# A change to a kernel

A Trainium2 kernel in raw Bass. Each change is traced through the code before it is run; then its result is given, and at the end why.

## The inputs

From the reference program:

~~~python
D_MODEL = 1024
BATCH = 1
SEQ = 1024
DEPTH = 2
DEC_BATCH = 1
DEC_SEQ = 32
PAST_LEN = 1024
CHUNK = 64
QBLOCK = 128
D_MIX = D_MODEL
M_HEADS = 8
M_DK = 64
M_DV = 64
M_WIDTH = M_HEADS * M_DV
A_HEADS = 8
NOPE_DIM = 64
ROPE_DIM = 32
V_DIM = 64
A_WIDTH = A_HEADS * V_DIM
Q_RANK = 256
KV_RANK = 256
ROPE_THETA = 10000.0
D_FF = -(-8 * D_MODEL // (3 * 256)) * 256
RMS_EPS = 1e-6
F_BIAS_INIT = 3.0
ATTN_SCALE = (NOPE_DIM + ROPE_DIM) ** -0.5
IN_SIZES = (M_HEADS * M_DK, M_HEADS * M_DK, M_WIDTH, M_WIDTH, 2 * M_HEADS, Q_RANK, KV_RANK, ROPE_DIM)
D_IN = 2 * M_HEADS * M_DK + 2 * M_WIDTH + 2 * M_HEADS + Q_RANK + KV_RANK + ROPE_DIM
kernel_name = "hymba_mlstm_mla_streaming_step"
_drawn_inputs = setup_inputs
def setup_inputs(seed: int = 0) -> dict:
    key = jax.random.key(seed)
    ks = jax.random.split(key, 24)
    f32 = jnp.float32
    def nrm(k, shape, scale):
        return jax.random.normal(k, shape, f32) * scale
    def gain(k, shape):
        return 1.0 + 0.05 * jax.random.normal(k, shape, f32)
    b_gates = jnp.concatenate([nrm(ks[8], (DEPTH, M_HEADS), 0.1),
                               F_BIAS_INIT + nrm(ks[9], (DEPTH, M_HEADS), 0.5)], axis=-1)
    return {
        "x_prompt": nrm(ks[0], (BATCH, SEQ, D_MODEL), 1.0),
        "x_sample": nrm(ks[1], (DEC_BATCH, DEC_SEQ, D_MODEL), 1.0),
        "cache_ckv": nrm(ks[2], (DEPTH, DEC_BATCH, PAST_LEN, KV_RANK), 1.0),
        "cache_krope": nrm(ks[3], (DEPTH, DEC_BATCH, PAST_LEN, ROPE_DIM), 1.0),
        "state_mlstm_C": nrm(ks[4], (DEPTH, DEC_BATCH, M_HEADS, M_DK, M_DV), 0.5),
        "state_mlstm_n": nrm(ks[5], (DEPTH, DEC_BATCH, M_HEADS, M_DK), 0.5),
        "state_mlstm_m": nrm(ks[6], (DEPTH, DEC_BATCH, M_HEADS), 1.0),
        "g_pre_mix": gain(ks[10], (DEPTH, D_MODEL)),
        "g_post_mix": gain(ks[11], (DEPTH, D_MODEL)),
        "g_pre_ffn": gain(ks[12], (DEPTH, D_MODEL)),
        "g_post_ffn": gain(ks[13], (DEPTH, D_MODEL)),
        "w_in": nrm(ks[7], (DEPTH, D_MODEL, D_IN), D_MODEL ** -0.5),
        "b_gates": b_gates,
        "g_mlstm_head": gain(ks[14], (DEPTH, M_WIDTH)),
        "g_q_norm": gain(ks[15], (DEPTH, Q_RANK)),
        "w_uq": nrm(ks[16], (DEPTH, Q_RANK, A_HEADS * (NOPE_DIM + ROPE_DIM)), Q_RANK ** -0.5),
        "g_kv_norm": gain(ks[17], (DEPTH, KV_RANK)),
        "w_ukv": nrm(ks[18], (DEPTH, KV_RANK, A_HEADS * (NOPE_DIM + V_DIM)), KV_RANK ** -0.5),
        "w_out": nrm(ks[19], (DEPTH, D_MIX, D_MODEL), D_MIX ** -0.5),
        "w_ffn_in": nrm(ks[20], (DEPTH, D_MODEL, 2 * D_FF), D_MODEL ** -0.5),
        "w_ffn_out": nrm(ks[21], (DEPTH, D_FF, D_MODEL), D_FF ** -0.5),
    }
def setup_inputs(seed=0):
    import zlib
    import numpy as np
    out = dict(_drawn_inputs(seed))
    spreads = {}
    factors = {'g_q_norm': 4.183}
    for name, (base, spread) in spreads.items():
        noise = np.random.default_rng([zlib.crc32(name.encode()), seed]).standard_normal(out[name].shape)
        drawn = base * np.exp(spread * noise) if base else spread * noise
        out[name] = jnp.asarray(drawn.astype(out[name].dtype))
    for name, factor in factors.items():
        out[name] = (out[name] * factor).astype(out[name].dtype)
    return out
~~~

## The kernel

This version passes the check below. Parts that the changes do not touch are left out, as marked.

~~~python
from contextlib import ExitStack
import concourse.bass as bass
from concourse import mybir
F32 = mybir.dt.float32
F32R = mybir.dt.float32r
ALU = mybir.AluOpType
ACT = mybir.ActivationFunctionType
AX = mybir.AxisListType.X
P = 128
D = 1024
KT = D // P
SEQ, DEC, PAST = 1024, 32, 1024
T = SEQ + DEC
NG = 3
TG = T // NG
LAYERS = 2
HEADS, HD = 8, 64
PAIRS = HEADS // 2
ROPE = 32
RANK = 256
DFF = 2816
FT = DFF // P
FG = FT // 2
CH = 9
TP = CH * P
CG = 3
KEYS = T + PAST
HB = HD + 1
SLAB = 1024
BANK = 512
EPS = 1e-6
SCALE = float(96) ** -0.5
NEG = -1e30
COL_Q, COL_K, COL_V, COL_O, COL_G = 0, 512, 1024, 1536, 2048
COL_CQ, COL_CKV, COL_KR = 2064, 2320, 2576
SLOT_PAIRS, SLOT_LATENT = (1, 0), (9, 8)
SLOT_HEADS, SLOT_OUT, SLOT_FFN = (11, 10), (15, 10), (19, 14)
RAW_USES = (52, 47)
SPLIT_USES = (41, 36, 22)
FFN_STEPS = ((1, 14), (2, 0), (0, 20), (1, 15), (2, 1), (0, 21))
FFN_LAST = ((1, 34), (2, 20), (0, 40), (1, 35), (2, 21))
PLAIN_0 = 47
SET_PAIRS, SET_OUT, SET_FFN = 1, (21, 0), (25, 4)
SET_USES = (91, 70)
TILES = 161
TILE_PAIRS, TILE_LATENT, TILE_OUT, TILE_FFN = 1, 17, 21, 29
NORMS = 6
SUMS = 4 * (KT - 1)
BLOCKS = []
for _kt in range(SEQ // P):
    if _kt * P < 512:
        BLOCKS.append((_kt, _kt * P, 512))
    BLOCKS.append((_kt, max(512, _kt * P), SEQ))
NB = len(BLOCKS)
MAX_BLOCKS = [(_i, _k, min(_k + BANK, (_i + 1) * P)) for _i in range(SEQ // P) for _k in range(0, (_i + 1) * P, BANK)]
NM = len(MAX_BLOCKS)
PREPARE = {1: ("q",), 3: ("kv0",), 4: ("kv1",), 5: ("v",), 6: ("sample",), 8: ("max0",), 9: ("max1",), 10: ("max2",), 11: ("max3",),
           12: ("mrow", "turn"), 13: ("out",)}
STAGES = ("q", "kv0", "kv1", "v", "sample", "max0", "max1", "max2", "max3", "mrow", "turn", "out")
def encoder_step(nc, a, o):
    with ExitStack() as ctx:
        def sb(name, cols, dt=F32, rows=P):
            return ctx.enter_context(nc.sbuf_tensor(name, [rows, cols], dt))
        def sem(name):
            return ctx.enter_context(nc.semaphore(name))
        X = sb("residual", KT * T)
        Y = sb("branch", KT * T)
        HH, HL = sb("act_hi", KT * T, F32R), sb("act_lo", KT * T, F32R)
        RH, RL = sb("small_hi", 3 * SLAB + 64, F32R), sb("small_lo", 3 * SLAB + 64, F32R)
        RAW = sb("slab_raw", 2 * SLAB)
        SH, SL = sb("slab_hi", 2 * SLAB, F32R), sb("slab_lo", 2 * SLAB, F32R)
        W2 = sb("work", 2 * T)
        SS = sb("sum_squares", T)
        RS = sb("rstd", T)
        N4 = sb("gates_by_token", CH * 32)
        UROW = sb("b_minus_m", TP, rows=8)
        IDN = sb("identity", P)
        ONES = sb("ones", P)
        CM = sb("causal", P)
        CONST = sb("constants", 2)
        BM = sb("pair_mask", 2 * HB)
        GN = sb("gains", LAYERS * 4 * KT)
        GM = sb("gain_mlstm", LAYERS * PAIRS)
        GC = sb("gain_latent", LAYERS * 4)
        BG = sb("gate_bias", LAYERS * 3, rows=8)
        SEL = sb("pair_select", PAIRS * P, rows=8)
        DEC_ALL = sb("decay_by_pair", PAIRS * CH)
        SMALL = sb("small", 64)
        PS = ctx.enter_context(nc.psum_tensor("acc", [P, 8 * BANK], F32))
        x_spill = nc.dram_tensor("x_spill", [P, KT * T], F32, kind="Internal").ap()
        def bank(b, w, rows=(0, P), off=0):
            return PS[rows[0]:rows[1], b * BANK + off:b * BANK + off + w]
        def pset(s, rows=(0, P)):
            return PS[rows[0]:rows[1], 3 * s * BANK:3 * (s + 1) * BANK].rearrange("p (n c) -> p n c", n=3)[:, :, 0:TG]
        def by(ap, n):
            return ap.rearrange("p (n c) -> p n c", n=n)
        def slab_parts(slot, c0, c1):
            if slot == 2:
                return RH[:, 2 * T + c0:2 * T + c1], RL[:, 2 * T + c0:2 * T + c1]
            return SH[:, slot * SLAB + c0:slot * SLAB + c1], SL[:, slot * SLAB + c0:slot * SLAB + c1]
        def xt(k):
            return X[:, k * T:(k + 1) * T]
        def yt(k):
            return Y[:, k * T:(k + 1) * T]
        QT, KTT, VT, OM = X[:, 0:TP], X[:, TP:2 * TP], X[:, 2 * TP:3 * TP], X[:, 3 * TP:3 * TP + T]
        KW = X[:, 4 * TP:5 * TP]
        VX = X[:, 5 * TP:5 * TP + CH * 2 * HB]
        C0 = 5 * TP + CH * 2 * HB
        CS = X[:, C0:C0 + 11 * 2 * HB]
        def cs(c, rows=(0, P), cols=(0, 2 * HB)):
            return X[rows[0]:rows[1], C0 + c * 2 * HB + cols[0]:C0 + c * 2 * HB + cols[1]]
        def gt(i, c0=0, c1=TP):
            return X[0:8, i * TP + c0:i * TP + c1]
        G4 = 5 * TP
        QTS = (QT, Y[:, 4 * T:4 * T + TP])
        KTS = (KTT, Y[:, 4 * T + TP:4 * T + 2 * TP])
        OMS = (OM, RS)
        PTG = (W2[:, 0:6 * P], Y[:, 4 * T + 2 * TP:4 * T + 2 * TP + 6 * P])
        WT = W2[:, 6 * P:12 * P]
        T1, UM = W2[:, 12 * P:12 * P + 3 * 2 * HB], Y[0:8, 7 * T:7 * T + 6 * P]
        HBUF, SQ = SS[:, 0:3 * P], SS[:, 3 * P:6 * P]
        CQ, CKV, KTO = 0, 2 * T, 2 * T + 2 * KEYS
        VO, PO = SEQ, 2 * SEQ
        QF, VTF, VS = 0, T, T + KEYS
        PF = VS + 17 * HD
        KRF, TRIG = 5280, 7360
        CACHE, STAGE = 4 * T, 4 * T + 8 * 288
        KRRAW = 7 * T
        KH, KL = (HH[:, KTO:KTO + SEQ], SH[:, SLAB:2 * SLAB]), (HL[:, KTO:KTO + SEQ], SL[:, SLAB:2 * SLAB])
        QH, QL = (RH[:, 0:SEQ], HH[:, KTO + SEQ:KTO + 2 * SEQ]), (RL[:, 0:SEQ], HL[:, KTO + SEQ:KTO + 2 * SEQ])
        KF = X[:, KRF:KRF + KEYS]
        PTS = RS[:, 0:9 * DEC]
# ... lines 133 to 139 left out
        emptied = [sem("set_emptied0"), sem("set_emptied1")]
        x_ready, x_spilled, x_back = sem("x_ready"), sem("x_spilled"), sem("x_back")
        in_turned, in_taken = sem("in_turned"), sem("in_taken")
        sq_ready, sq_added = sem("sq_ready"), sem("sq_added")
        csq_ready, csq_added = sem("csq_ready"), sem("csq_added")
        ms_ready, rs_ready = sem("ms_ready"), sem("rs_ready")
        scaled, hi_ready, h_ready = sem("scaled"), sem("hi_ready"), sem("h_ready")
        f_ready, softplus_ready, args_ready = sem("f_ready"), sem("softplus_ready"), sem("args_ready")
        gate_exps, gate_turned, gates_ready = sem("gate_exps"), sem("gate_turned"), sem("gates_ready")
        m_stored = sem("m_stored")
# ... lines 150 to 172 left out
        mid_ready = sem("mid_ready")
        mix_hi, mix_ready = sem("mix_hi"), sem("mix_ready")
        silu_ready, ff_ready = sem("silu_ready"), sem("ff_ready")
        y_zeroed = sem("y_zeroed")
        out_turned, out_staged = sem("out_turned"), sem("out_staged")
        out_stored = sem("out_stored")
        CONSTS = 16 * 26
        block = ctx.enter_context(nc.Block())
        @block.sync
        def _(sp):
            w_in = a["w_in"].rearrange("l (k p) c -> l p k c", p=P)
            w_fi = a["w_ffn_in"].rearrange("l (k p) c -> l p k c", p=P)
            w_o = a["w_out"].rearrange("l (k p) c -> l p k c", p=P)
            w_uq = a["w_uq"].rearrange("l (k p) (h c) -> l p k h c", p=P, h=HEADS)
            w_ukv = a["w_ukv"].rearrange("l (k p) c -> l p k c", p=P)
            def slab(l, slot, use, source):
                sp.wait_ge(raw_free[slot], l * RAW_USES[slot] + use + 1)
                dst = RAW[:, slot * SLAB:(slot + 1) * SLAB]
                if len(source.shape) == 4:
                    dst, source = dst.rearrange("p (k c) -> p k c", k=KT), source.rearrange("l p k c -> (l p) k c")
                sp.dma_start(dst, source).then_inc(raw_landed[slot], 16)
            with sp.Fori(0, LAYERS) as l:
                one = bass.ds(l, 1)
                sp.wait_ge(raw_free[0], l * RAW_USES[0] + 1)
                g = RAW[:, 0:SLAB].rearrange("p (k c) -> p k c", k=KT)
                for dst, src, n in ((0, COL_G, 8), (32, COL_G + 8, 8), (64, COL_KR, 32), (96, COL_KR + 16, 16), (112, COL_KR, 16)):
                    sp.dma_start(g[:, :, dst:dst + n], w_in[one, :, :, src:src + n].rearrange("l p k c -> (l p) k c")).then_inc(gate_raw_landed, 16)
                with sp.Fori(0, PAIRS) as p:
                    for i, col in enumerate((COL_Q, COL_K, COL_V, COL_O)):
                        slab(l, i % 2, SLOT_PAIRS[i % 2] + 2 * p + i // 2, w_in[one, :, :, bass.ds(p * P + col, P)])
                for i in range(4):
                    slab(l, i % 2, SLOT_LATENT[i % 2] + i // 2, w_in[one, :, :, COL_CQ + i * P:COL_CQ + (i + 1) * P])
                with sp.Fori(0, PAIRS) as p:
                    sp.wait_ge(raw_free[0], l * RAW_USES[0] + SLOT_HEADS[0] + p + 1)
                    hs = RAW[:, 0:SLAB].rearrange("p (k c) -> p k c", k=2)
                    for h in range(2):
                        b = h * 256
                        for dst, src, n in ((0, 0, 96), (96, 80, 16), (112, 64, 16)):
                            sp.dma_start(hs[:, :, b + dst:b + dst + n],
                                         w_uq[one, :, :, bass.ds(2 * p + h, 1), src:src + n].rearrange("l p k h c -> (l p) k (h c)"))\
                              .then_inc(head_raw_landed, 16)
                        sp.dma_start(hs[:, :, b + 128:b + 256],
                                     w_ukv[one, :, :, bass.ds(p * 256 + h * 128, 128)].rearrange("l p k c -> (l p) k c")).then_inc(head_raw_landed, 16)
                with sp.Fori(0, KT // 2) as m:
                    for i in range(2):
                        slab(l, i, SLOT_OUT[i] + m, w_o[one, :, :, bass.ds(m * 256 + i * P, P)])
                def ffn_in(slot, use, tile, up):
                    slab(l, slot, use, w_fi[one, :, :, bass.ds(tile * P + up * DFF, P)])
                def ffn_out(slot, use, tile):
                    slab(l, slot, use, a["w_ffn_out"][one, bass.ds(tile * P, P), :].rearrange("l p c -> (l p) c"))
                u0, u1 = SLOT_FFN
                ffn_in(0, u0, 0, 0)
                with sp.Fori(0, FG - 1) as g_:
                    ffn_in(1, u1 + 3 * g_, 2 * g_, 1)
                    ffn_in(0, u0 + 1 + 3 * g_, 2 * g_ + 1, 0)
                    ffn_in(1, u1 + 1 + 3 * g_, 2 * g_ + 1, 1)
                    ffn_in(0, u0 + 2 + 3 * g_, 2 * g_ + 2, 0)
                    ffn_out(1, u1 + 2 + 3 * g_, 2 * g_)
                    ffn_out(0, u0 + 3 + 3 * g_, 2 * g_ + 1)
                n = 3 * (FG - 1)
                ffn_in(1, u1 + n, FT - 2, 1)
                ffn_in(0, u0 + 1 + n, FT - 1, 0)
                ffn_in(1, u1 + 1 + n, FT - 1, 1)
                ffn_out(0, u0 + 2 + n, FT - 2)
                ffn_out(1, u1 + 2 + n, FT - 1)
        @block.gpsimd
        def _(pool):
            for s in range(2):
                pool.memset(RAW[:, s * SLAB:(s + 1) * SLAB], 0.0).then_inc(raw_free[s], 1)
            pool.wait_ge(const_loaded, CONSTS)
            def split(l, slot, use, landed, count, to=None, to_use=None):
                to, to_use = (slot, use) if to is None else (to, to_use)
                pool.wait_ge(landed, count)
                pool.wait_ge(slab_free[to], l * SPLIT_USES[to] + to_use + 1)
                raw = RAW[:, slot * SLAB:(slot + 1) * SLAB]
                hi, lo = slab_parts(to, 0, SLAB)
                pool.tensor_tensor(hi, raw, ONES[:, 0:1].broadcast_to([P, SLAB]), ALU.mult)
                pool.drain()
                pool.tensor_tensor(lo, raw, hi, ALU.subtract).then_inc(slab_ready[to], 1)
                pool.drain().then_inc(raw_free[slot], 1)
            def plain_split(l, slot, use, skipped=0, to=None, to_use=None):
                per_layer = PLAIN_0 if slot == 0 else RAW_USES[1]
                split(l, slot, use, raw_landed[slot], (l * per_layer + use - skipped + 1) * 16, to, to_use)
            with pool.Fori(0, LAYERS) as l:
                split(l, 0, 0, gate_raw_landed, (l + 1) * 16 * 5)
                with pool.Fori(0, PAIRS) as p:
                    for i in range(4):
                        plain_split(l, i % 2, SLOT_PAIRS[i % 2] + 2 * p + i // 2, 1 - i % 2)
                for i in range(4):
                    plain_split(l, i % 2, SLOT_LATENT[i % 2] + i // 2, 1 - i % 2)
                def head_slab(p):
                    split(l, 0, SLOT_HEADS[0] + p, head_raw_landed, (l * PAIRS + p + 1) * 16 * 8)
                def lo_parts(p, h):
                    hd = (l * PAIRS + p) * 2 + h
                    pool.wait_ge(qhi_ready, hd + 1)
                    pool.tensor_tensor(QL[h][0:96], X[0:96, QF:QF + SEQ], QH[h][0:96], ALU.subtract).then_inc(q_split, 1)
                    pool.wait_ge(khi_ready, hd + 1)
                    pool.tensor_tensor(KL[h][0:64], KF[0:64, 0:SEQ], KH[h][0:64], ALU.subtract).then_inc(k_split, 1)
                head_slab(0)
                lo_parts(0, 0)
                with pool.Fori(0, PAIRS - 1) as p:
                    lo_parts(p, 1)
                    head_slab(p + 1)
                    lo_parts(p + 1, 0)
                lo_parts(PAIRS - 1, 1)
                with pool.Fori(0, KT // 2) as m:
                    for i in range(2):
                        plain_split(l, i, SLOT_OUT[i] + m, 5 if i == 0 else 0)
                u0, u1 = SLOT_FFN
                plain_split(l, 0, u0, 5, 0, u0)
                with pool.Fori(0, FG - 1) as g:
                    for i in range(6):
                        slot = (i + 1) % 2
                        to, use = FFN_STEPS[i]
                        plain_split(l, slot, (u1 if slot else u0 + 1) + 3 * g + i // 2, 0 if slot else 5, to, use + 2 * g)
                for i, (to, use) in enumerate(FFN_LAST):
                    slot = (i + 1) % 2
                    plain_split(l, slot, (u1 if slot else u0 + 1) + 3 * (FG - 1) + i // 2, 0 if slot else 5, to, use)
        @block.tensor
        def _(pe):
            def three(out, wh, wl, xh, xl, first, last):
                pe.matmul(out, wh, xh, start=first, stop=False)
                pe.matmul(out, wl, xh, start=False, stop=False)
                return pe.matmul(out, wh, xl, start=False, stop=last)
            def wait_slab(l, slot, use):
                pe.wait_ge(slab_ready[slot], l * SPLIT_USES[slot] + use + 1)
            def wait_set(l, s, use):
                pe.wait_ge(emptied[s], l * SET_USES[s] + use + 1)
            def product_step(l, slot, slot_use, s, set_use, k, frees=()):
                frees = list(frees)
                if k == 0:
                    wait_slab(l, slot, slot_use)
                    wait_set(l, s, set_use)
                wh, wl = slab_parts(slot, k * P, (k + 1) * P)
                for n in range(NG):
                    x = slice(k * T + n * TG, k * T + (n + 1) * TG)
                    out = bank(3 * s + n, TG)
                    mm = pe.matmul(out, wh, HH[:, x], start=k == 0, stop=False)
                    if k == 0 and frees:
                        mm.then_inc(slab_free[frees.pop(0)], 1)
                    pe.matmul(out, wl, HH[:, x], start=False, stop=False)
                    mm = pe.matmul(out, wh, HL[:, x], start=False, stop=k == KT - 1)
                return mm
            def product(l, slot, slot_use, s, set_use, frees=(), ready=None):
                for k in range(KT):
                    if ready is not None:
                        ready(k)
                    mm = product_step(l, slot, slot_use, s, set_use, k, frees)
                return mm
            def mean_square(l, i, summed, count):
                pe.wait_ge(summed, count)
                for n in range(NG):
                    mm = pe.matmul(bank(n, TG), ONES[:, :], SS[:, n * TG:(n + 1) * TG], start=True, stop=True)
                mm.then_inc(ms_ready, 1)
# ... lines 327 to 335 left out
                mm.then_inc(in_turned, 1)
            pe.wait_ge(in_taken, CH)
            with pe.Fori(0, LAYERS) as l:
                mean_square(l, 0, sq_added, l * SUMS + KT - 1)
                mm = product(l, 0, 0, 0, 0, ready=lambda k: pe.wait_ge(h_ready, l * 2 * KT + k + 1))
                mm.then_inc(tile_done, 1)
                pe.drain().then_inc(slab_free[0], 1)
                pe.wait_ge(gate_exps, l * 4 + 4)
# ... lines 344 to 348 left out
                def fill(p, a, b):
                    for t in range(a, b):
                        i, k = t // KT, t % KT
                        mm = product_step(l, i % 2, SLOT_PAIRS[i % 2] + 2 * p + i // 2, 0, SET_PAIRS + 4 * p + i, k,
                                          frees=(1 - i % 2,) if i else ())
                        if k == KT - 1:
                            mm.then_inc(tile_done, 1)
# ... lines 356 to 376 left out
                    def u_rows(g):
                        pe.wait_ge(um_ready, u * 3 + g + 1)
                        for h in range(2):
                            mm = pe.matmul(bank(3 + h, 3 * P), ONES[0:8, :], UM[0:8, h * 384:(h + 1) * 384], start=True, stop=True)
                        mm.then_inc(u_ready, 1)
# ... lines 382 to 571 left out
                with pe.Fori(0, KT // 2) as m:
                    product(l, 0, SLOT_OUT[0] + m, 0, SET_OUT[0] + m, ready=lambda k: pe.wait_ge(mix_ready, l * KT + k + 1)).then_inc(tile_done, 1)
                    product(l, 1, SLOT_OUT[1] + m, 1, SET_OUT[1] + m, frees=(0,)).then_inc(tile_done, 1)
                    pe.drain().then_inc(slab_free[1], 1)
                mean_square(l, 3, sq_added, l * SUMS + 2 * (KT - 1))
                mean_square(l, 4, sq_added, l * SUMS + 3 * (KT - 1))
                def inner(step, s, set_use, frees, ready=None):
                    slot, use = step
                    product(l, slot, use, s, set_use, frees, ready).then_inc(tile_done, 1)
                def outer(g, slots, s0, set_uses, frees):
                    for slot, use in slots:
                        wait_slab(l, slot, use)
                    pe.wait_ge(ff_ready, (l * FG + g + 1) * 2)
                    for m in range(KT):
                        s = (s0 + m) % 2
                        wait_set(l, s, set_uses[s] + m // 2)
                        for j in range(2):
                            wh, wl = slab_parts(slots[j][0], m * P, (m + 1) * P)
                            for n in range(NG):
                                x = slice(j * T + n * TG, j * T + (n + 1) * TG)
                                out = bank(3 * s + n, TG)
                                mm = pe.matmul(out, wh, RH[:, x], start=j == 0, stop=False)
                                if m == j == n == 0:
                                    mm.then_inc(slab_free[frees], 1)
                                pe.matmul(out, wl, RH[:, x], start=False, stop=False)
                                mm = pe.matmul(out, wh, RL[:, x], start=False, stop=j == 1)
                        mm.then_inc(tile_done, 1)
                    for slot, _ in slots:
                        pe.drain().then_inc(slab_free[slot], 1)
                s0, s1 = SET_FFN
                inner((0, SLOT_FFN[0]), 0, s0, (), lambda k: pe.wait_ge(h_ready, l * 2 * KT + KT + k + 1))
                pe.drain().then_inc(slab_free[0], 1)
                with pe.Fori(0, FG - 1) as g:
                    step = [(slot, use + 2 * g) for slot, use in FFN_STEPS]
# ... lines 606 to 612 left out
                inner(FFN_LAST[1], 0, s0 + 1 + n6, (1,))
                inner(FFN_LAST[2], 1, s1 + 1 + n6, (2,))
                outer(FG - 1, FFN_LAST[3:5], 0, (s0 + 2 + n6, s1 + 2 + n6), 0)
                mean_square(l, 5, sq_added, l * SUMS + 4 * (KT - 1))
            pe.wait_ge(x_ready, LAYERS + 1)
            for c in range(CH):
                w = P if c < CH - 1 else DEC
                if c >= 4:
# ... lines 621 to 623 left out
                mm.then_inc(out_turned, 1)
        @block.scalar
        def _(act):
            def squares(l, i, src):
                for k in range(KT):
                    if k >= 2:
                        act.wait_ge(sq_added, l * SUMS + i * (KT - 1) + max(k - 2, 1))
                    act.activation(W2[:, (k % 2) * T:(k % 2 + 1) * T], src(k), ACT.Square).then_inc(sq_ready, 1)
            def rstd(l, i, width):
                act.wait_ge(ms_ready, l * NORMS + i + 1)
                act.activation(by(RS[:, :], 3), pset(0), ACT.Ln, bias=CONST[:, 0:1], scale=1.0 / width)
                act.drain()
                act.activation(RS[:, :], RS[:, :], ACT.Exp, scale=-0.5).then_inc(rs_ready, 1)
            def hi_of_h(l, i):
                for k in range(KT):
                    act.wait_ge(scaled, l * 2 * KT + i * KT + k + 1)
                    act.activation(HH[:, k * T:(k + 1) * T], W2[:, (k % 2) * T:(k % 2 + 1) * T], ACT.Copy).then_inc(hi_ready, 1)
            act.dma_start(IDN[:, :], a["identity"]).then_inc(const_loaded, 16)
            act.dma_start(CM[:, :], a["causal"]).then_inc(const_loaded, 16)
            act.dma_start(BM[:, :], a["pair_mask"]).then_inc(const_loaded, 16)
# ... lines 644 to 668 left out
            act.wait_ge(const_loaded, CONSTS)
            with act.Fori(0, LAYERS) as l:
                one = bass.ds(l, 1)
                act.wait_ge(x_ready, l + 1)
                act.dma_start(x_spill, X[:, :]).then_inc(x_spilled, 16)
                squares(l, 0, xt)
                rstd(l, 0, D)
                hi_of_h(l, 0)
                act.wait_ge(f_ready, l + 1)
# ... lines 678 to 689 left out
                def fill(p, par, a, b):
                    for i in range(a // KT, b // KT):
                        act.wait_ge(tile_done, l * TILES + TILE_PAIRS + 4 * p + i + 1)
                        if isinstance(p, int) and p == PAIRS:
                            dst, func, scale = X[:, i * T:(i + 1) * T], ACT.Copy, 1.0
                        else:
                            dst, func, scale = ((QTS[par], ACT.Copy, 1.0), (KTS[par], ACT.Copy, HD ** -0.5), (VT, ACT.Copy, 1.0),
                                                (OMS[par], ACT.Sigmoid, 1.0))[i]
                        act.activation(by(dst[:, 0:T], 3), pset(0), func, scale=scale).then_inc(emptied[0], 1)
# ... lines 699 to 807 left out
                def finish(p, h):
                    act.wait_ge(pv_done, ((l * PAIRS + p) * 2 + h + 1) * NB)
                    act.activation(W2[0:64, 0:SEQ], PS[64:128, 6 * BANK:8 * BANK], ACT.Ln)
                    act.drain()
                    act.activation(W2[0:64, 0:SEQ], W2[0:64, 0:SEQ], ACT.Exp, scale=-1.0).then_inc(rden_ready, 1)
# ... lines 813 to 849 left out
                act.dma_start(X[:, :], x_spill).then_inc(x_back, 16)
                for k in range(KT):
                    act.activation(HH[:, k * T:(k + 1) * T], yt(k), ACT.Copy).then_inc(mix_hi, 1)
                for s in range(2):
                    act.wait_ge(emptied[s], l * SET_USES[s] + SET_FFN[s] + 1)
                squares(l, 1, yt)
                rstd(l, 3, D)
                act.wait_ge(x_ready, l + 1)
                act.wait_ge(mid_ready, l + 1)
                squares(l, 2, xt)
                rstd(l, 4, D)
                hi_of_h(l, 1)
                act.wait_ge(h_ready, (l + 1) * 2 * KT)
                act.wait_ge(tile_done, l * TILES + TILE_FFN + 1)
                act.activation(by(W2[:, 0:T], 3), pset(0), ACT.Silu).then_inc(emptied[0], 1)
                with act.Fori(0, FG - 1) as g:
                    base = l * TILES + TILE_FFN + 12 * g
# ... lines 867 to 869 left out
                    act.wait_ge(tile_done, base + 5)
                    act.activation(by(W2[:, 0:T], 3), pset(0), ACT.Silu).then_inc(emptied[0], 1)
                act.wait_ge(tile_done, l * TILES + TILE_FFN + 12 * (FG - 1) + 3)
                act.wait_ge(ff_ready, (l * FG + FG - 1) * 2 + 1)
                act.activation(by(W2[:, T:2 * T], 3), pset(0), ACT.Silu).then_inc(emptied[0], 1)
                for s in range(2):
                    act.wait_ge(emptied[s], (l + 1) * SET_USES[s] + 1)
                squares(l, 3, yt)
                rstd(l, 5, D)
            for c in range(CH):
                act.wait_ge(out_staged, c + 1)
# ... lines 881 to 885 left out
            act.wait_ge(m_stored, 32 * LAYERS)
            act.wait_ge(state_stored, 16 + 128 * PAIRS * LAYERS)
            for s in range(3):
                act.wait_ge(nat_stored[s], 32 * 3 * LAYERS)
        @block.vector
        def _(dve):
            def add_squares(l, i):
                for k in range(1, KT):
                    if k > 1:
                        dve.drain()
                    dve.wait_ge(sq_ready, (l * 4 + i) * KT + k + 1)
                    dve.tensor_tensor(SS[:, :], W2[:, 0:T] if k == 1 else SS[:, :], W2[:, (k % 2) * T:(k % 2 + 1) * T], ALU.add)\
                       .then_inc(sq_added, 1)
            def normed(l, i, norm):
                dve.wait_ge(rs_ready, l * NORMS + norm + 1)
                gain = 0 if i == 0 else 2
                def lo(k):
                    dve.wait_ge(hi_ready, l * 2 * KT + i * KT + k + 1)
                    dve.tensor_tensor(HL[:, k * T:(k + 1) * T], W2[:, (k % 2) * T:(k % 2 + 1) * T], HH[:, k * T:(k + 1) * T], ALU.subtract)\
                       .then_inc(h_ready, 1)
                for k in range(KT):
                    if k >= 2:
                        dve.drain()
                    dve.scalar_tensor_tensor(out=W2[:, (k % 2) * T:(k % 2 + 1) * T], in0=xt(k),
                                             scalar=GN[:, bass.ds((l * 4 + gain) * KT + k, 1)], in1=RS[:, :], op0=ALU.mult, op1=ALU.mult)\
                       .then_inc(scaled, 1)
                    if k >= 1:
                        dve.drain()
                        lo(k - 1)
                dve.drain()
                lo(KT - 1)
            def residual(l, norm, gain, signal):
                dve.wait_ge(rs_ready, l * NORMS + norm + 1)
                for k in range(KT):
                    dve.scalar_tensor_tensor(out=yt(k), in0=yt(k), scalar=GN[:, bass.ds((l * 4 + gain) * KT + k, 1)], in1=RS[:, :],
                                             op0=ALU.mult, op1=ALU.mult)
                    dve.drain()
                    x = dve.tensor_tensor(xt(k), xt(k), yt(k), ALU.add)
                x.then_inc(signal, 1)
            for s in range(2):
                dve.memset(SH[:, s * SLAB:(s + 1) * SLAB].bitcast(F32), 0.0).then_inc(slab_free[s], 1)
                dve.memset(RS[:, 32 + 8 * s:40 + 8 * s], 0.0).then_inc(emptied[s], 1)
            dve.memset(RH[:, 2 * T:2 * T + SLAB].bitcast(F32), 0.0).then_inc(slab_free[2], 1)
            dve.memset(RS[:, 0:8], 0.0).then_inc(mout_done, 1)
# ... lines 930 to 932 left out
            for c in range(CH):
                w = P if c < CH - 1 else DEC
                dve.wait_ge(in_turned, c + 1)
                src = PS[:, 2 * (c % 4) * BANK:2 * (c % 4 + 1) * BANK].rearrange("p (k c) -> p k c", k=KT)[:, :, 0:w]
                dve.tensor_copy(X[:, :].rearrange("p (k c) -> p k c", k=KT)[:, :, c * P:c * P + w], src).then_inc(in_taken, 1)
            dve.drain()
            dve.memset(RS[:, 24:32], 0.0).then_inc(x_ready, 1)
            with dve.Fori(0, LAYERS) as l:
                add_squares(l, 0)
                normed(l, 0, 0)
                bias = lambda i: BG[:, bass.ds(l * 3 + i, 1)]
                g3 = lambda i: by(gt(i, 0, T), 3)
# ... lines 945 to 1001 left out
                    def per_token(q, c0, c1, inner):
                        cols = N4[:, :].rearrange("p (c j) -> p c j", c=CH)[:, c0:c1, ds(2 * p + 8 * q, 2)]
                        return cols.unsqueeze(3).broadcast_to([P, c1 - c0, 2, inner])
# ... lines 1005 to 1011 left out
                    def u_rows(g):
                        for h in range(2):
                            m = dve.tensor_scalar(UM[0:8, h * 384:(h + 1) * 384], UROW[:, g * 384:(g + 1) * 384],
                                                  IDN[0:8, ds(2 * p + h, 1)], None, ALU.mult)
                        m.then_inc(um_ready, 1)
                    def exponents(g):
                        dve.wait_ge(u_ready, u * 3 + g + 1)
                        dve.tensor_tensor(PTG[g % 2].rearrange("p (h c t) -> p h c t", h=2, c=3),
                                          PS[:, 3 * BANK:5 * BANK].rearrange("p (h r) -> p h r", h=2)[:, :, 0:384].rearrange("p h (c t) -> p h c t", c=3),
                                          CM[:, :].unsqueeze(1).unsqueeze(1).broadcast_to([P, 2, 3, P]), ALU.add).then_inc(dm_ready, 1)
# ... lines 1022 to 1180 left out
                def finish(p, h):
                    dve.wait_ge(rden_ready, (l * PAIRS + p) * 2 + h + 1)
                    col = (4 + p) * T
                    out = Y[64 * h:64 * h + 64, col:col + SEQ] if isinstance(p, int) else Y[64 * h:64 * h + 64, bass.ds(col, SEQ)]
                    dve.tensor_tensor(out, PS[0:64, 6 * BANK:8 * BANK], W2[0:64, 0:SEQ], ALU.mult).then_inc(prompt_out, 1)
# ... lines 1186 to 1218 left out
                for k in range(KT):
                    dve.wait_ge(mix_hi, l * KT + k + 1)
                    dve.tensor_tensor(HL[:, k * T:(k + 1) * T], yt(k), HH[:, k * T:(k + 1) * T], ALU.subtract).then_inc(mix_ready, 1)
                with dve.Fori(0, KT // 2) as m:
                    for i in range(2):
                        dve.wait_ge(tile_done, l * TILES + TILE_OUT + 2 * m + i + 1)
                        dve.tensor_copy(by(Y[:, bass.ds((2 * m + i) * T, T)], 3), pset(i)).then_inc(emptied[i], 1)
                add_squares(l, 1)
                dve.wait_ge(x_back, (l + 1) * 16)
                residual(l, 3, 1, mid_ready)
                dve.drain()
                add_squares(l, 2)
                normed(l, 1, 4)
                dve.memset(Y[:, :], 0.0).then_inc(y_zeroed, 1)
                def inner(g, j, tile, gate_emptied):
                    w, f = slice(j * T, (j + 1) * T), slice(j * T, (j + 1) * T)
                    dve.wait_ge(tile_done, tile + 1)
                    dve.wait_ge(emptied[0], gate_emptied)
                    dve.tensor_tensor(by(W2[:, w], 3), pset(1), by(W2[:, w], 3), ALU.mult).then_inc(emptied[1], 1)
                    dve.drain()
                    dve.tensor_copy(RH[:, f], W2[:, w])
                    dve.drain()
                    dve.tensor_tensor(RL[:, f], W2[:, w], RH[:, f], ALU.subtract).then_inc(ff_ready, 1)
                def outer(tile, s0):
                    for m in range(KT):
                        s = (s0 + m) % 2
                        dve.wait_ge(tile_done, tile + m + 1)
                        dve.tensor_tensor(by(yt(m), 3), pset(s), by(yt(m), 3), ALU.add).then_inc(emptied[s], 1)
                base0 = l * SET_USES[0] + SET_FFN[0] + 1
                with dve.Fori(0, FG - 1) as g:
                    tile = l * TILES + TILE_FFN + 12 * g
                    inner(g, 0, tile + 1, base0 + 6 * g + 1)
                    inner(g, 1, tile + 3, base0 + 6 * g + 2)
                    outer(tile + 5, 1)
                tile = l * TILES + TILE_FFN + 12 * (FG - 1)
                inner(FG - 1, 0, tile + 1, base0 + 6 * (FG - 1) + 1)
                inner(FG - 1, 1, tile + 3, base0 + 6 * (FG - 1) + 2)
                outer(tile + 4, 0)
                dve.drain()
                add_squares(l, 3)
                residual(l, 5, 3, x_ready)
                dve.drain()
            for c in range(CH):
# ... lines 1262 to 1266 left out
_INS = ['x_prompt', 'x_sample', 'cache_ckv', 'cache_krope', 'state_mlstm_C', 'state_mlstm_n', 'state_mlstm_m',
        'g_pre_mix', 'g_post_mix', 'g_pre_ffn', 'g_post_ffn', 'w_in', 'b_gates', 'g_mlstm_head',
        'g_q_norm', 'w_uq', 'g_kv_norm', 'w_ukv', 'w_out', 'w_ffn_in', 'w_ffn_out']
_OUTS = [('y_prompt', (1, SEQ, D)), ('y_sample', (1, DEC, D)),
# ... lines 1271 to 1274 left out
def shape_constants():
# ... lines 1276 to 1288 left out
    return {
# ... lines 1290 to 1293 left out
        "constants": np.tile(np.array([[EPS, 1.0]], np.float32), (P, 1)),
# ... lines 1295 to 1298 left out
def kernel(**inputs):
# ... lines 1300 to 1304 left out
    for name, value in [(n, inputs[n]) for n in _INS] + list(shape_constants().items()):
        v = _np.ascontiguousarray(value)
        arrays[f"in_{name}"] = v
        a[name] = nc.dram_tensor(f"in_{name}", v.shape, mybir.dt.from_np(v.dtype), kind="ExternalInput").ap()
    for name, shape in _OUTS:
        o[name] = nc.dram_tensor(f"out_{name}", shape, F32, kind="ExternalOutput").ap()
# ... lines 1311 to 1314 left out
~~~

## The check

Each version is built for the chip and then run in the instruction-level simulator with its race detector on. The run must end, and the outputs must be finite and agree with the reference within bounds. A version can fail by a data race, a semaphore race, a deadlock, NaN or inf, wrong values, a read of memory that it has not written, or a refusal by the build. The simulator fills memory that was never written with NaN and refuses most reads of bytes that still belong to an earlier tile. The race detector takes semaphore waits and drains, with what follows from them, as order. Queue order serves between TensorE's matmuls and transposes, except in the row-tile case below; on another engine it does not order a compute instruction's write after an earlier compute instruction's read, whatever the distance. It also counts as data races, when nothing orders them, two engines on one PSUM bank and 32-partition quadrant, reads included; two matmuls from different row tiles of one tiling mode into one bank and quadrant; and two Pool instructions in which different Q7 cores both read or both write the same 16 partitions, the cores being counted from each operand's start partition. A wait on an engine's compute instruction covers its earlier compute instructions. Most reads of SBUF or PSUM bytes last written under another tensor's name are refused, padding included.

## Change 1, to the kernel above

~~~diff
--- before.py
+++ after.py
@@ -45,7 +45,10 @@
 TILES = 161
 TILE_PAIRS, TILE_LATENT, TILE_OUT, TILE_FFN = 1, 17, 21, 29
 NORMS = 6
-SUMS = 4 * (KT - 1)
+SUMS = 2 * (KT - 1) + 2 * KT
+SUMS_OF = (0, KT - 1, 2 * KT - 1, 3 * KT - 2, SUMS)
+LO_POOL = (1, 3, 5)
+LO_DVE = (0, 2, 4, 6, 7)
 BLOCKS = []
 for _kt in range(SEQ // P):
     if _kt * P < 512:
@@ -143,7 +146,7 @@
         sq_ready, sq_added = sem("sq_ready"), sem("sq_added")
         csq_ready, csq_added = sem("csq_ready"), sem("csq_added")
         ms_ready, rs_ready = sem("ms_ready"), sem("rs_ready")
-        scaled, hi_ready, h_ready = sem("scaled"), sem("hi_ready"), sem("h_ready")
+        scaled, hi_ready, h_ready, h_ready_pool = sem("scaled"), sem("hi_ready"), sem("h_ready"), sem("h_ready_pool")
         f_ready, softplus_ready, args_ready = sem("f_ready"), sem("softplus_ready"), sem("args_ready")
         gate_exps, gate_turned, gates_ready = sem("gate_exps"), sem("gate_turned"), sem("gates_ready")
         m_stored = sem("m_stored")
@@ -173,7 +176,6 @@
         mid_ready = sem("mid_ready")
         mix_hi, mix_ready = sem("mix_hi"), sem("mix_ready")
         silu_ready, ff_ready = sem("silu_ready"), sem("ff_ready")
-        y_zeroed = sem("y_zeroed")
         out_turned, out_staged = sem("out_turned"), sem("out_staged")
         out_stored = sem("out_stored")
         CONSTS = 16 * 26
@@ -253,8 +255,19 @@
             def plain_split(l, slot, use, skipped=0, to=None, to_use=None):
                 per_layer = PLAIN_0 if slot == 0 else RAW_USES[1]
                 split(l, slot, use, raw_landed[slot], (l * per_layer + use - skipped + 1) * 16, to, to_use)
+            def before_norm(l, i):
+                for k in range(1, KT):
+                    if k > 1:
+                        pool.drain()
+                    pool.wait_ge(sq_ready, (l * 4 + 2 * i) * KT + k + 1)
+                    pool.tensor_tensor(SS[:, :], W2[:, 0:T] if k == 1 else SS[:, :], W2[:, (k % 2) * T:(k % 2 + 1) * T], ALU.add)\
+                        .then_inc(sq_added, 1)
+                for k in LO_POOL:
+                    pool.wait_ge(hi_ready, (l * 2 + i) * KT + k + 1)
+                    pool.tensor_tensor(HL[:, k * T:(k + 1) * T], yt(k), HH[:, k * T:(k + 1) * T], ALU.subtract).then_inc(h_ready_pool, 1)
             with pool.Fori(0, LAYERS) as l:
                 split(l, 0, 0, gate_raw_landed, (l + 1) * 16 * 5)
+                before_norm(l, 0)
                 with pool.Fori(0, PAIRS) as p:
                     for i in range(4):
                         plain_split(l, i % 2, SLOT_PAIRS[i % 2] + 2 * p + i // 2, 1 - i % 2)
@@ -280,6 +293,7 @@
                         plain_split(l, i, SLOT_OUT[i] + m, 5 if i == 0 else 0)
                 u0, u1 = SLOT_FFN
                 plain_split(l, 0, u0, 5, 0, u0)
+                before_norm(l, 1)
                 with pool.Fori(0, FG - 1) as g:
                     for i in range(6):
                         slot = (i + 1) % 2
@@ -319,6 +333,13 @@
                         ready(k)
                     mm = product_step(l, slot, slot_use, s, set_use, k, frees)
                 return mm
+            def h_tile(l, i):
+                def wait(k):
+                    if k in LO_POOL:
+                        pe.wait_ge(h_ready_pool, (l * 2 + i) * len(LO_POOL) + LO_POOL.index(k) + 1)
+                    else:
+                        pe.wait_ge(h_ready, (l * 2 + i) * len(LO_DVE) + LO_DVE.index(k) + 1)
+                return wait
             def mean_square(l, i, summed, count):
                 pe.wait_ge(summed, count)
                 for n in range(NG):
@@ -336,8 +357,8 @@
                 mm.then_inc(in_turned, 1)
             pe.wait_ge(in_taken, CH)
             with pe.Fori(0, LAYERS) as l:
-                mean_square(l, 0, sq_added, l * SUMS + KT - 1)
-                mm = product(l, 0, 0, 0, 0, ready=lambda k: pe.wait_ge(h_ready, l * 2 * KT + k + 1))
+                mean_square(l, 0, sq_added, l * SUMS + SUMS_OF[1])
+                mm = product(l, 0, 0, 0, 0, ready=h_tile(l, 0))
                 mm.then_inc(tile_done, 1)
                 pe.drain().then_inc(slab_free[0], 1)
                 pe.wait_ge(gate_exps, l * 4 + 4)
@@ -573,8 +594,8 @@
                     product(l, 0, SLOT_OUT[0] + m, 0, SET_OUT[0] + m, ready=lambda k: pe.wait_ge(mix_ready, l * KT + k + 1)).then_inc(tile_done, 1)
                     product(l, 1, SLOT_OUT[1] + m, 1, SET_OUT[1] + m, frees=(0,)).then_inc(tile_done, 1)
                     pe.drain().then_inc(slab_free[1], 1)
-                mean_square(l, 3, sq_added, l * SUMS + 2 * (KT - 1))
-                mean_square(l, 4, sq_added, l * SUMS + 3 * (KT - 1))
+                mean_square(l, 3, sq_added, l * SUMS + SUMS_OF[2])
+                mean_square(l, 4, sq_added, l * SUMS + SUMS_OF[3])
                 def inner(step, s, set_use, frees, ready=None):
                     slot, use = step
                     product(l, slot, use, s, set_use, frees, ready).then_inc(tile_done, 1)
@@ -599,7 +620,7 @@
                     for slot, _ in slots:
                         pe.drain().then_inc(slab_free[slot], 1)
                 s0, s1 = SET_FFN
-                inner((0, SLOT_FFN[0]), 0, s0, (), lambda k: pe.wait_ge(h_ready, l * 2 * KT + KT + k + 1))
+                inner((0, SLOT_FFN[0]), 0, s0, (), h_tile(l, 1))
                 pe.drain().then_inc(slab_free[0], 1)
                 with pe.Fori(0, FG - 1) as g:
                     step = [(slot, use + 2 * g) for slot, use in FFN_STEPS]
@@ -613,8 +634,8 @@
                 inner(FFN_LAST[1], 0, s0 + 1 + n6, (1,))
                 inner(FFN_LAST[2], 1, s1 + 1 + n6, (2,))
                 outer(FG - 1, FFN_LAST[3:5], 0, (s0 + 2 + n6, s1 + 2 + n6), 0)
-                mean_square(l, 5, sq_added, l * SUMS + 4 * (KT - 1))
-            pe.wait_ge(x_ready, LAYERS + 1)
+                mean_square(l, 5, sq_added, l * SUMS + SUMS_OF[4])
+            pe.wait_ge(x_ready, (LAYERS + 1) * KT)
             for c in range(CH):
                 w = P if c < CH - 1 else DEC
                 if c >= 4:
@@ -624,11 +645,14 @@
                 mm.then_inc(out_turned, 1)
         @block.scalar
         def _(act):
-            def squares(l, i, src):
+            def square(l, i, k, src):
+                act.activation(W2[:, (k % 2) * T:(k % 2 + 1) * T], src, ACT.Square).then_inc(sq_ready, 1)
+            def squares_of_x(l, i, ready):
                 for k in range(KT):
+                    act.wait_ge(ready, l * KT + k + 1)
                     if k >= 2:
-                        act.wait_ge(sq_added, l * SUMS + i * (KT - 1) + max(k - 2, 1))
-                    act.activation(W2[:, (k % 2) * T:(k % 2 + 1) * T], src(k), ACT.Square).then_inc(sq_ready, 1)
+                        act.wait_ge(sq_added, l * SUMS + SUMS_OF[i] + max(k - 2, 1))
+                    square(l, i, k, xt(k))
             def rstd(l, i, width):
                 act.wait_ge(ms_ready, l * NORMS + i + 1)
                 act.activation(by(RS[:, :], 3), pset(0), ACT.Ln, bias=CONST[:, 0:1], scale=1.0 / width)
@@ -637,7 +661,7 @@
             def hi_of_h(l, i):
                 for k in range(KT):
                     act.wait_ge(scaled, l * 2 * KT + i * KT + k + 1)
-                    act.activation(HH[:, k * T:(k + 1) * T], W2[:, (k % 2) * T:(k % 2 + 1) * T], ACT.Copy).then_inc(hi_ready, 1)
+                    act.activation(HH[:, k * T:(k + 1) * T], yt(k), ACT.Copy).then_inc(hi_ready, 1)
             act.dma_start(IDN[:, :], a["identity"]).then_inc(const_loaded, 16)
             act.dma_start(CM[:, :], a["causal"]).then_inc(const_loaded, 16)
             act.dma_start(BM[:, :], a["pair_mask"]).then_inc(const_loaded, 16)
@@ -669,9 +693,9 @@
             act.wait_ge(const_loaded, CONSTS)
             with act.Fori(0, LAYERS) as l:
                 one = bass.ds(l, 1)
-                act.wait_ge(x_ready, l + 1)
+                act.preload_act_table_set("natural_log_exp_and_others")
+                squares_of_x(l, 0, x_ready)
                 act.dma_start(x_spill, X[:, :]).then_inc(x_spilled, 16)
-                squares(l, 0, xt)
                 rstd(l, 0, D)
                 hi_of_h(l, 0)
                 act.wait_ge(f_ready, l + 1)
@@ -850,16 +874,15 @@
                 act.dma_start(X[:, :], x_spill).then_inc(x_back, 16)
                 for k in range(KT):
                     act.activation(HH[:, k * T:(k + 1) * T], yt(k), ACT.Copy).then_inc(mix_hi, 1)
-                for s in range(2):
-                    act.wait_ge(emptied[s], l * SET_USES[s] + SET_FFN[s] + 1)
-                squares(l, 1, yt)
+                with act.Fori(0, KT // 2) as m:
+                    for i in range(2):
+                        act.wait_ge(emptied[i], l * SET_USES[i] + SET_OUT[i] + m + 2)
+                        act.wait_ge(sq_added, l * SUMS + SUMS_OF[1] + 2 * m + i - 1)
+                        square(l, 1, i, Y[:, bass.ds((2 * m + i) * T, T)])
                 rstd(l, 3, D)
-                act.wait_ge(x_ready, l + 1)
-                act.wait_ge(mid_ready, l + 1)
-                squares(l, 2, xt)
+                squares_of_x(l, 2, mid_ready)
                 rstd(l, 4, D)
                 hi_of_h(l, 1)
-                act.wait_ge(h_ready, (l + 1) * 2 * KT)
                 act.wait_ge(tile_done, l * TILES + TILE_FFN + 1)
                 act.activation(by(W2[:, 0:T], 3), pset(0), ACT.Silu).then_inc(emptied[0], 1)
                 with act.Fori(0, FG - 1) as g:
@@ -872,9 +895,12 @@
                 act.wait_ge(tile_done, l * TILES + TILE_FFN + 12 * (FG - 1) + 3)
                 act.wait_ge(ff_ready, (l * FG + FG - 1) * 2 + 1)
                 act.activation(by(W2[:, T:2 * T], 3), pset(0), ACT.Silu).then_inc(emptied[0], 1)
-                for s in range(2):
-                    act.wait_ge(emptied[s], (l + 1) * SET_USES[s] + 1)
-                squares(l, 3, yt)
+                act.preload_act_table_set("natural_log_exp_and_others")
+                for m in range(KT):
+                    s = m % 2
+                    act.wait_ge(emptied[s], (l + 1) * SET_USES[s] + 1 - (KT // 2 - 1 - m // 2))
+                    act.wait_ge(sq_added, l * SUMS + SUMS_OF[3] + max(m - 1, 0))
+                    square(l, 3, m, yt(m))
                 rstd(l, 5, D)
             for c in range(CH):
                 act.wait_ge(out_staged, c + 1)
@@ -889,30 +915,22 @@
                 act.wait_ge(nat_stored[s], 32 * 3 * LAYERS)
         @block.vector
         def _(dve):
-            def add_squares(l, i):
-                for k in range(1, KT):
-                    if k > 1:
-                        dve.drain()
-                    dve.wait_ge(sq_ready, (l * 4 + i) * KT + k + 1)
-                    dve.tensor_tensor(SS[:, :], W2[:, 0:T] if k == 1 else SS[:, :], W2[:, (k % 2) * T:(k % 2 + 1) * T], ALU.add)\
-                       .then_inc(sq_added, 1)
+            def add_square(l, i, k, n):
+                dve.wait_ge(sq_ready, (l * 4 + i) * KT + k + 1)
+                dve.tensor_tensor(SS[:, :], SS[:, :], W2[:, n * T:(n + 1) * T], ALU.add).then_inc(sq_added, 1)
             def normed(l, i, norm):
                 dve.wait_ge(rs_ready, l * NORMS + norm + 1)
                 gain = 0 if i == 0 else 2
                 def lo(k):
-                    dve.wait_ge(hi_ready, l * 2 * KT + i * KT + k + 1)
-                    dve.tensor_tensor(HL[:, k * T:(k + 1) * T], W2[:, (k % 2) * T:(k % 2 + 1) * T], HH[:, k * T:(k + 1) * T], ALU.subtract)\
-                       .then_inc(h_ready, 1)
+                    if k in LO_DVE:
+                        dve.wait_ge(hi_ready, l * 2 * KT + i * KT + k + 1)
+                        dve.tensor_tensor(HL[:, k * T:(k + 1) * T], yt(k), HH[:, k * T:(k + 1) * T], ALU.subtract).then_inc(h_ready, 1)
                 for k in range(KT):
-                    if k >= 2:
-                        dve.drain()
-                    dve.scalar_tensor_tensor(out=W2[:, (k % 2) * T:(k % 2 + 1) * T], in0=xt(k),
+                    dve.scalar_tensor_tensor(out=yt(k), in0=xt(k),
                                              scalar=GN[:, bass.ds((l * 4 + gain) * KT + k, 1)], in1=RS[:, :], op0=ALU.mult, op1=ALU.mult)\
                        .then_inc(scaled, 1)
                     if k >= 1:
-                        dve.drain()
                         lo(k - 1)
-                dve.drain()
                 lo(KT - 1)
             def residual(l, norm, gain, signal):
                 dve.wait_ge(rs_ready, l * NORMS + norm + 1)
@@ -920,8 +938,7 @@
                     dve.scalar_tensor_tensor(out=yt(k), in0=yt(k), scalar=GN[:, bass.ds((l * 4 + gain) * KT + k, 1)], in1=RS[:, :],
                                              op0=ALU.mult, op1=ALU.mult)
                     dve.drain()
-                    x = dve.tensor_tensor(xt(k), xt(k), yt(k), ALU.add)
-                x.then_inc(signal, 1)
+                    dve.tensor_tensor(xt(k), xt(k), yt(k), ALU.add).then_inc(signal, 1)
             for s in range(2):
                 dve.memset(SH[:, s * SLAB:(s + 1) * SLAB].bitcast(F32), 0.0).then_inc(slab_free[s], 1)
                 dve.memset(RS[:, 32 + 8 * s:40 + 8 * s], 0.0).then_inc(emptied[s], 1)
@@ -936,9 +953,8 @@
                 src = PS[:, 2 * (c % 4) * BANK:2 * (c % 4 + 1) * BANK].rearrange("p (k c) -> p k c", k=KT)[:, :, 0:w]
                 dve.tensor_copy(X[:, :].rearrange("p (k c) -> p k c", k=KT)[:, :, c * P:c * P + w], src).then_inc(in_taken, 1)
             dve.drain()
-            dve.memset(RS[:, 24:32], 0.0).then_inc(x_ready, 1)
+            dve.memset(RS[:, 24:32], 0.0).then_inc(x_ready, KT)
             with dve.Fori(0, LAYERS) as l:
-                add_squares(l, 0)
                 normed(l, 0, 0)
                 bias = lambda i: BG[:, bass.ds(l * 3 + i, 1)]
                 g3 = lambda i: by(gt(i, 0, T), 3)
@@ -1219,17 +1235,21 @@
                 for k in range(KT):
                     dve.wait_ge(mix_hi, l * KT + k + 1)
                     dve.tensor_tensor(HL[:, k * T:(k + 1) * T], yt(k), HH[:, k * T:(k + 1) * T], ALU.subtract).then_inc(mix_ready, 1)
+                dve.memset(SS[:, :], 0.0)
+                dve.drain()
                 with dve.Fori(0, KT // 2) as m:
                     for i in range(2):
                         dve.wait_ge(tile_done, l * TILES + TILE_OUT + 2 * m + i + 1)
                         dve.tensor_copy(by(Y[:, bass.ds((2 * m + i) * T, T)], 3), pset(i)).then_inc(emptied[i], 1)
-                add_squares(l, 1)
+                        add_square(l, 1, 2 * m + i, i)
                 dve.wait_ge(x_back, (l + 1) * 16)
                 residual(l, 3, 1, mid_ready)
                 dve.drain()
-                add_squares(l, 2)
                 normed(l, 1, 4)
-                dve.memset(Y[:, :], 0.0).then_inc(y_zeroed, 1)
+                dve.drain()
+                dve.wait_ge(h_ready_pool, (l + 1) * 2 * len(LO_POOL))
+                dve.memset(Y[:, :], 0.0)
+                dve.memset(SS[:, :], 0.0)
                 def inner(g, j, tile, gate_emptied):
                     w, f = slice(j * T, (j + 1) * T), slice(j * T, (j + 1) * T)
                     dve.wait_ge(tile_done, tile + 1)
@@ -1239,11 +1259,13 @@
                     dve.tensor_copy(RH[:, f], W2[:, w])
                     dve.drain()
                     dve.tensor_tensor(RL[:, f], W2[:, w], RH[:, f], ALU.subtract).then_inc(ff_ready, 1)
-                def outer(tile, s0):
+                def outer(tile, s0, last=False):
                     for m in range(KT):
                         s = (s0 + m) % 2
                         dve.wait_ge(tile_done, tile + m + 1)
                         dve.tensor_tensor(by(yt(m), 3), pset(s), by(yt(m), 3), ALU.add).then_inc(emptied[s], 1)
+                        if last and m >= 1:
+                            add_square(l, 3, m - 1, (m - 1) % 2)
                 base0 = l * SET_USES[0] + SET_FFN[0] + 1
                 with dve.Fori(0, FG - 1) as g:
                     tile = l * TILES + TILE_FFN + 12 * g
@@ -1253,9 +1275,9 @@
                 tile = l * TILES + TILE_FFN + 12 * (FG - 1)
                 inner(FG - 1, 0, tile + 1, base0 + 6 * (FG - 1) + 1)
                 inner(FG - 1, 1, tile + 3, base0 + 6 * (FG - 1) + 2)
-                outer(tile + 4, 0)
-                dve.drain()
-                add_squares(l, 3)
+                outer(tile + 4, 0, last=True)
+                dve.drain()
+                add_square(l, 3, KT - 1, 1)
                 residual(l, 5, 3, x_ready)
                 dve.drain()
             for c in range(CH):
~~~

### Trace

1. Hunks in order.
   - Constants: `SUMS` = 14+16 = 30, `SUMS_OF` = (0,7,15,22,30), and tiles split between `LO_POOL` and `LO_DVE`.
   - Semaphores: `h_ready_pool` is added and `y_zeroed` dropped.
   - Pool: `before_norm` adds squares into SS from W2 and writes HL from `yt(k)` and HH, called after the first split and after split u0.
   - PE: `h_tile` waits, new `sq_added` counts, and a final `x_ready` wait of 24.
   - ACT: per-tile squares with new waits, `hi_of_h` reading Y, table preloads, a later x_spill DMA, and a removed `h_ready` wait.
   - DVE: `add_square` into zeroed SS, `normed` writing Y with drains removed, per-tile signals in `residual`, memsets of Y and SS, and adds inside the two producing loops.

2. Do the counts agree? Per layer, `sq_added` gets 7 (Pool), 8 (DVE), 7 (Pool), 8 (DVE) = 30, with waits at 7, 15, 22, 30. `sq_ready` stays 8 per group. `x_ready` starts at 8 and gains 8 per layer: layer 0 waits 1..8, layer 1 waits 9..16, the end waits 24. `h_ready` rises 5 and `h_ready_pool` 3 per norm, and `.index(k)+1` matches. The counts agree.

3. Do Pool and DVE race on `sq_added`? DVE's group 1 adds need `sq_ready` from squares that follow the whole mixing stage, after `mean_square(l, 0,...)` consumed Pool's 7. Pool's group 2 needs squares waiting on `mid_ready`, after `rstd(l, 3, D)`. Each group is ordered behind the last by `ms_ready`, `rs_ready` and these signals.

4. Pool's sum. At k=1 it reads both W2 halves; from k=2 it has `pool.drain()` before touching SS. ACT's square k=2 and k=3 wait one add, k=4 waits two, k=7 waits five, so each W2 half is free before reuse. SS was last read by PE; that read increments `ms_ready`, and the chain through ACT and DVE reaches the new square. The operands are SBUF, legal for Pool, starting at partition 0.

5. `normed` writes `yt(k)` without drains. Does `lo(k-1)` see its input? It waits `hi_ready`, and the ACT copy waited `scaled` for that tile. Tile 7 is alike. In Y, layer 1's earlier read is `residual`, followed by `dve.drain()`. Pool's late Y reads are covered by PE waiting `h_ready_pool` before `tile_done`, which ACT waits before filling `QTS[1]`. Other early users of Y may lie in lines left out of mlstm and prepare.

6. HL by Pool: before norm 1, the earlier PE reads end before `mean_square(l, 4,...)`, whose increment leads to `rs_ready`, `scaled` and `hi_ready`. The Y memset follows a drain and `dve.wait_ge(h_ready_pool, (l + 1) * 2 * len(LO_POOL))`; ACT's Y reads are covered by the wait inside `lo(7)`. The SS memset beside it follows PE's read through `rs_ready`. Removing ACT's `h_ready` wait is consistent, since W2 no longer holds the normed tile.

7. The mixing loop: is SS ordered from one add to the next without a drain? DVE's order is copy 0, add 0, copy 1, add 1, copy 2, add 2. Square k waits `emptied[i]` at SET_OUT+m+2, which is copy k itself: for k=0 set 0 count 23, for k=1 set 1 count 2, for k=7 set 1 count 5. Copy k stands after add k-1 on DVE, and a wait on it covers add k-1. Add k then waits `sq_ready` from square k. The initial memset is drained. W2: square 2 also requires add 0. This loop closes through ACT.

8. The last `outer` has the same adds in another order. Its body issues the Y update for m with `.then_inc(emptied[s], 1)`, and only then `if last and m >= 1: add_square(l, 3, m - 1, (m - 1) % 2)`. DVE's order is yt0, yt1, add0, yt2, add1, yt3, add2, ..., yt7, add6, drain, add7. Does anything order add 0 before add 1, both in place on `SS[:, :]`?
   - Add 1 waits `sq_ready` for square 1. That square waits `emptied[1]` at `(l + 1) * 70 + 1 - 3`, the update yt1, which stands before add 0. Its `sq_added` wait is 22 + max(0,0) = 22, met before add 0. Neither covers add 0.
   - yt2 stands between, waiting `tile_done` for m=2. PE's m=2 uses set 0 and needs only yt0's `emptied[0]`, which precedes add 0.
   - There is no drain in `outer` or `add_square`; the replaced `add_squares` had `dve.drain()` for k > 1.

9. Middle trip: add 4 waits square 4, which waits yt4 and `sq_added` 22+3 = 25, thus adds 0..2. DVE's order there is yt4, add3, yt5, add4. The wait on yt4 covers up to add 2. PE's tile for yt5 needs set 1 emptied by yt3, earlier still. Add 3 stays unordered. Last: add 6 waits square 6, which covers add 4; add 5 lies after yt6. Only add 7 is safe, by the drain.

10. Can queue order stand in? The Trainium skill says the VectorE flush between instructions is not a data-visibility fence and a same-engine read after write needs a semaphore, though it also measures that one intervening op removes the stale read. yt(k+1) does intervene, so the numbers could still be right on hardware. But add k writes SS after add k-1 read it, and under the check queue order on this engine does not order a write after an earlier read at any distance. The conflict is the whole SS tile, 1056 columns, for k=1..6.

11. Remaining places. W2 in this tail: square m waits adds through m-2, so its half is free. Squares 0 and 1 wait yt0 and yt1, after `inner`'s last W2 read. `mean_square(l, 5,...)` waits 30, the final add. `x_spill` is issued after all eight `x_ready` waits. No wait cycle appears: square m needs yt m and add m-2, both issued before add m. `preload_act_table_set` is a builder call whose acceptance the printed lines do not settle.

12. Weighing. Counts, HL, Y and the mixing loop hold. The one fault found is the undrained in-place sum into SS in the last `outer`, unordered on every schedule and already met in layer 0. The forecast is a data race on SS between consecutive VectorE adds; the remaining doubt is whether the intervening Y update is accepted as order.

Verdict before the run: it fails with a data race (chance of passing: 15 in 100).

### Result

The version failed with a data race.

~~~text
RaceCondition: Single-core race (core 0)
READ(sum_squares) without proper synchronization with prior op WRITE(sum_squares) which is DVE instruction #1043, but this READ is only synchronized with DVE instructions through #1042.
Prior Instruction I-9390 : DVE TensorTensor wait:S[sq_ready]>=R[DVE_tmp_9387] out=[dt.float32@sum_squares_set:[[1056, 128], [1, 1056]]] in=[dt.float32@sum_squares_set:[[1056, 128], [1, 1056]], dt.float32@work_set:[[2112, 128], [1, 1056]]] op=AluOpType.add  update:S[sq_added]++1
Current Instruction I-9398 : DVE TensorTensor wait:S[sq_ready]>=R[DVE_tmp_9395] out=[dt.float32@sum_squares_set:[[1056, 128], [1, 1056]]] in=[dt.float32@sum_squares_set:[[1056, 128], [1, 1056]], dt.float32@work_set+1056:[[2112, 128], [1, 1056]]] op=AluOpType.add  update:S[sq_added]++1
~~~

## Trying a fix

Step 8 found it. I-9390, add 0 from `work_set` offset 0, is DVE #1043. I-9398, add 1 from offset 1056, reads `sum_squares` ordered only through #1042, the Y update that square 1 waited on. A drain before each add in `outer` supplies the order.

~~~diff
--- before.py
+++ after.py
@@ -1266,4 +1266,5 @@
                         dve.tensor_tensor(by(yt(m), 3), pset(s), by(yt(m), 3), ALU.add).then_inc(emptied[s], 1)
                         if last and m >= 1:
+                            dve.drain()
                             add_square(l, 3, m - 1, (m - 1) % 2)
                 base0 = l * SET_USES[0] + SET_FFN[0] + 1
~~~

Each drain stands after add k-1 and before add k, so both the read and the write of SS are ordered for k=1 to 6; the existing drain serves add 7. No count or semaphore changes, and a drain waits only for earlier VectorE work, so no wait cycle appears. The mixing loop already closes through ACT. The remaining risk is a fault hidden later, in the second layer or its left-out lines. Chance of passing: 86 in 100.

The patched version passed the check.

The run confirms that drains before the adds in the last `outer` remove the race; the patched version was not run on a chip. It is real order and cures the fault. The drain before add 0 is unneeded, and each drain also orders its add after the preceding Y update, which the sum does not need. A drain before that Y update, for m at least 2, would also serve.

## Why change 1 failed

The check accepts only a wait or a drain as order between VectorE instructions on SS. The old `add_squares` supplied it with `dve.drain()` for `k > 1`.

For a chip it is unclear. The Trainium skill's VectorE page says queue order does not make a same-engine read-after-write safe, but one intervening op removed the stale read in its measurement, and a Y update intervenes here (not run).

The trace in hindsight. The forecast was right, by the real cause. Step 8 decided it, with step 9 extending it to later adds. Step 9's "Only add 7 is safe, by the drain" is too narrow: add 0 is safe too, since its `SS` memset is followed by the drains in `inner`. The unordered adds are k = 1 to 6, as step 10 counts. Step 10 argued from a write after a read, while the message names the read after the write; both stand on the same pair.

The result settles step 12's doubt: the intervening Y update is not accepted as order. It also settles step 11's: the build accepted `preload_act_table_set`. Step 5 left some early users of Y to omitted lines; the patched version passed with no race on Y reported. No second fault showed.

When an in-place accumulation is interleaved with its producers and its drain is dropped, check that a drain stands between each add and the previous one, or that each add's wait covers the previous add, by reaching it or a later compute instruction of its engine; the same helper can be ordered in one loop and not in another.
